# A change to a kernel

A Trainium2 kernel in raw Bass. Each change is traced through the code before it is run; then its result is given, and at the end why.

## The inputs

From the reference program:

~~~python
D_MODEL = 1024
BATCH = 1
SEQ = 512
DEPTH = 2
DEC_BATCH = 8
DEC_SEQ = 8
PAST_LEN = 4096
PAGE_SIZE = 128
CONV_WIDTH = 512
CONV_K = 3
RET_HEADS = 4
RET_DK = 128
RET_DV = 256
RET_QK_WIDTH = RET_HEADS * RET_DK
RET_V_WIDTH = RET_HEADS * RET_DV
RET_CHUNK = 128
MEM_LEN = 256
MEM_HEADS = 4
MEM_HEAD_DIM = 128
MEM_WIDTH = MEM_HEADS * MEM_HEAD_DIM
N_BRANCH = 3
D_FF = 4 * D_MODEL
ROPE_BASE = 10000.0
LN_EPS = 1e-5
GN_EPS = 1e-6
DEEPNORM_ALPHA = (2 * DEPTH) ** 0.25
DEEPNORM_BETA = (8 * DEPTH) ** -0.25
SPLITS = (CONV_WIDTH, CONV_WIDTH, CONV_WIDTH, RET_QK_WIDTH, RET_QK_WIDTH,
          RET_V_WIDTH, RET_V_WIDTH, MEM_WIDTH, N_BRANCH * D_MODEL)
IN_WIDTH = sum(SPLITS)
kernel_name = "hybrid_conv_retention_memory_deepnorm_step"
_drawn_inputs = setup_inputs
def setup_inputs(seed: int = 0) -> dict:
    key = jax.random.key(seed)
    ks = jax.random.split(key, 24)
    f32 = jnp.float32
    nrm = lambda k, shape, scale: jax.random.normal(k, shape, f32) * scale
    return {
        "x_prompt": nrm(ks[0], (BATCH, SEQ, D_MODEL), 1.0),
        "x_sample": nrm(ks[1], (DEC_BATCH, DEC_SEQ, D_MODEL), 1.0),
        "cache_mem_k": nrm(ks[2], (DEPTH, DEC_BATCH, MEM_LEN, MEM_HEADS, MEM_HEAD_DIM), 1.0),
        "cache_mem_v": nrm(ks[3], (DEPTH, DEC_BATCH, MEM_LEN, MEM_HEADS, MEM_HEAD_DIM), 1.0),
        "state_conv": nrm(ks[4], (DEPTH, DEC_BATCH, CONV_K - 1, CONV_WIDTH), 1.0),
        "state_ret": nrm(ks[5], (DEPTH, DEC_BATCH, RET_HEADS, RET_DK, RET_DV), RET_DK ** -0.5),
        "mem_prompt": nrm(ks[6], (BATCH, MEM_LEN, D_MODEL), 1.0),
        "w_in": nrm(ks[7], (DEPTH, D_MODEL, IN_WIDTH), D_MODEL ** -0.5),
        "b_gate": nrm(ks[8], (DEPTH, N_BRANCH * D_MODEL), 0.02),
        "conv_w": nrm(ks[9], (DEPTH, CONV_K, CONV_WIDTH), CONV_K ** -0.5),
        "ret_gn_g": 1.0 + nrm(ks[10], (DEPTH, RET_V_WIDTH), 0.02),
        "w_conv_out": nrm(ks[11], (DEPTH, CONV_WIDTH, D_MODEL), CONV_WIDTH ** -0.5),
        "w_ret_out": nrm(ks[12], (DEPTH, RET_V_WIDTH, D_MODEL), RET_V_WIDTH ** -0.5),
        "w_mem_out": nrm(ks[13], (DEPTH, MEM_WIDTH, D_MODEL), MEM_WIDTH ** -0.5),
        "w_out": nrm(ks[14], (DEPTH, D_MODEL, D_MODEL), DEEPNORM_BETA * D_MODEL ** -0.5),
        "w_mem_kv": nrm(ks[15], (DEPTH, D_MODEL, 2 * MEM_WIDTH), D_MODEL ** -0.5),
        "ln1_g": 1.0 + nrm(ks[16], (DEPTH, D_MODEL), 0.02),
        "ln1_b": nrm(ks[17], (DEPTH, D_MODEL), 0.02),
        "w_up": nrm(ks[18], (DEPTH, D_MODEL, D_FF), D_MODEL ** -0.5),
        "w_down": nrm(ks[19], (DEPTH, D_FF, D_MODEL), DEEPNORM_BETA * D_FF ** -0.5),
        "ln2_g": 1.0 + nrm(ks[20], (DEPTH, D_MODEL), 0.02),
        "ln2_b": nrm(ks[21], (DEPTH, D_MODEL), 0.02),
    }
def setup_inputs(seed=0):
    import zlib
    import numpy as np
    out = dict(_drawn_inputs(seed))
    spreads = {}
    factors = {'b_gate': 8.0, 'ret_gn_g': 8.0}
    for name, (base, spread) in spreads.items():
        noise = np.random.default_rng([zlib.crc32(name.encode()), seed]).standard_normal(out[name].shape)
        drawn = base * np.exp(spread * noise) if base else spread * noise
        out[name] = __import__('jax').numpy.asarray(drawn.astype(out[name].dtype))
    for name, factor in factors.items():
        out[name] = (out[name] * factor).astype(out[name].dtype)
    return out
~~~

## The kernel

This version passes the check below. Parts that the changes do not touch are left out, as marked.

~~~python
import numpy as np
import concourse.bass as bass
from concourse import mybir
F32 = mybir.dt.float32
F32R = mybir.dt.float32r
ALU = mybir.AluOpType
ACT = mybir.ActivationFunctionType
AX = mybir.AxisListType
DEPTH = 2
D = 1024
SEQ, NB, TS = 512, 8, 8
NS = NB * TS
N = NS + SEQ
HALF = N // 2
P = 128
KT = D // P
# ... lines 17 to 26 left out
PAD = NB * (TS + 2) + SEQ + 2
C_CB, C_CC, C_CH, C_RQ, C_MQ, C_GATE = 0, 512, 1024, 1536, 4608, 5120
# ... lines 29 to 34 stand in the diff
KV_RING = 5
SHIFT_TILES = 2
# ... lines 37 to 43 stand in the diff
K_QDP = K_DMS + H * NS
K_QDS = K_QDP + H * P
# ... lines 46 to 53 stand in the diff
for _c in range(NCH):
    SIDE[0] += [("sc", _c), ("kv", _c)]
# ... lines 56 to 74 left out
def layers(nc, xT, memT, kT_cache, v_cache, conv_state, ret_state, w_in, w_conv_out, w_ret_out,
# ... lines 76 to 78 left out
    def place(name, shape, dt, offset=None):
        size = 4 * int(np.prod(shape[1:]))
        if offset is None:
            offset, at[0] = at[0], at[0] + (size + 31) // 32 * 32
        return nc.alloc_sbuf_tensor_at(name, shape, dt, offset=offset)
    def here():
        return at[0]
    stage = place("stage", [P, 2, KT, 2 * P], F32)
    w_hi = place("w_hi", [P, RING, PIECE], F32R)
    w_lo = place("w_lo", [P, RING, PIECE], F32R)
    x_hi = place("x_hi", [P, KT, N], F32R)
    x_lo = place("x_lo", [P, KT, N], F32R)
    a_bhi = here()
    b_hi = place("b_hi", [P, KT, N], F32R)
    a_blo = here()
    b_lo = place("b_lo", [P, KT, N], F32R)
# ... lines 95 to 105 left out
    S = place("S", [P, H, DV], F32, a_r + 8192)
    on = place("on", [P, H, DV], F32, a_r + 12288)
    prod = place("prod", [P, 512], F32, a_r + 16384)
    a_g = here()
# ... lines 110 to 115 left out
    def c_at(name, shape, dt, first):
        return place(name, shape, dt, a_c + 4 * first)
# ... lines 118 to 149 left out
    s_raw = place("s_raw", [P, 4, HALF], F32, a_g)
    part = place("part", [P, 4, HALF], F32, a_g + 4 * 4 * HALF)
    relu_odd = place("relu_odd", [P, 2, N], F32, a_g + 4 * 8 * HALF)
    shift = c_at("shift", [P, N], F32, 9728)
    racc, dacc, sqacc, var = (place(n, [P, N], F32, a_g + 4 * N * i)
# ... lines 155 to 163 stand in the diff
    nb = place("nb", [P, 2, H], F32)
    rs = place("rs", [P, 2, H], F32)
# ... lines 166 to 176 left out
    def const3(first, a, b, p=P):
# ... lines 178 to 187 left out
    gp = nc.alloc_psum_tensor("gp", [P, 4, 512], F32)
    qb = nc.alloc_psum_tensor("qb", [P, 4, 512], F32)
    def pair(par):
        return gp[:, 2 * par:2 * par + 2, 0:HALF]
    COLS = (slice(0, HALF), slice(HALF, N))
    def halves(ap):
        return ap.rearrange("p (a b) -> p a b", a=2)
    sem = nc.alloc_semaphore
    split_done = sem("split_done")
    tile_done = sem("tile_done")
    pair_free = [sem(f"pair_free{i}") for i in range(2)]
    stage_full = [sem(f"stage_full{i}") for i in range(2)]
    hi_done = sem("hi_done")
# ... lines 201 to 204 left out
    table_in, vec_in, hist_in, mem_in = (sem(n) for n in ("table_in", "vec_in", "hist_in", "mem_in"))
    x_in = [[sem(f"x_in{h}_{p}") for p in range(KT // 2)] for h in range(2)]
    x_cast = [sem(f"x_cast{h}") for h in range(2)]
    rope_in = sem("rope_in")
# ... lines 209 to 254 left out
    s_made, s_high, s_split = sem("s_made"), sem("s_high"), sem("s_split")
    b12_in, t_made, t_high, t_split = sem("b12_in"), sem("t_made"), sem("t_high"), sem("t_split")
# ... lines 257 to 262 stand in the diff
        eng.wait_ge(side_full[bank], use(l, bank, tag))
    def drained(eng, l, bank, tag):
# ... lines 265 to 272 stand in the diff
        return sq[:, k % 2, COLS[h]]
    def seven_slot(w, n):
        return w[:, n // 2, n % 2 * 4 * P:(n % 2 + 1) * 4 * P].rearrange("p (k c) -> p k c", k=4)
    def value_rows(w, s, k):
        return w[:, s, k * 4 * P:(k + 1) * 4 * P]
    def value_bank(j, t):
# ... lines 279 to 294 stand in the diff
        return (relu, relu_odd)[p % 2]
# ... lines 296 to 298 left out
    def _(sp):
        def load(l, t, half, src, after=None):
            sp.wait_ge(split_done, l * TILES + (t + 2 if after is None else after))
            rows = src.shape[0] * src.shape[1] // P
            sp.dma_start(stage[:, half, 0:rows, :], src.rearrange("l (k p) c -> p (l k) c", p=P)).then_inc(stage_full[half], 16)
        def four(l, t, w, col, rows=slice(0, D), after=None):
            for i in range(2):
                load(l, t + 2 * i, i, w[bass.ds(l, 1), rows, bass.ds(col + i * 2 * P, 2 * P)], after)
        def value_loads(l, t, col):
            for s in range(RING):
                sp.wait_ge(split_done, l * TILES + t + (4 if t == T_RV else s + 1))
                for half in range(2):
                    src = w_in[bass.ds(l, 1), bass.ds(2 * s * P, 2 * P), bass.ds(col + half * 2 * P, 2 * P)]
# ... lines 312 to 353 left out
        for h in range(2):
            for k in range(KT):
                sp.wait_ge(y_ready[h], k + 1)
                sp.dma_start(yT[k * P:(k + 1) * P, COLS[h]], y[:, k, COLS[h]]).then_inc(y_out, 16)
        sp.wait_ge(y_out, 32 * KT)
        sp.wait_ge(km_out, 32 * DEPTH)
        sp.wait_ge(st_out, 16 * DEPTH)
        sp.wait_ge(tail_out, 16 * DEPTH)
        for i in range(STATE_RING):
            sp.wait_ge(s_out_done[i], 16 * state_loads(i) * DEPTH)
# ... lines 364 to 372 stand in the diff
                    pool.wait_ge(prod_done, 7 * behind[1] + min(2 * s + 2, 7))
                    if s == 1:
                        for i in (1, 0):
                            hidden_low(l, behind[0], 2, i)
                if s % 2 == 0 and not high_made:
                    pool.wait_ge(stage_full[s // 2], l * (TILES * 4) + first * 4 + 16)
                pool.sem_inc(split_begun, 1)
                nk = rows[s // 2]
                raw = stage[:, s // 2, 0:nk, (s % 2) * P:(s % 2 + 1) * P]
                hi, lo = (w[:, s, 0:nk * P].rearrange("p (k c) -> p k c", k=nk) for w in (w_hi, w_lo))
                if not high_made:
                    nc.gpsimd.tensor_scalar(hi, raw, 1.0, 1.0, ALU.mult, ALU.mult).then_inc(hi_done, 1)
                pool.wait_ge(hi_done, n + s + 1)
                for k in range(0, nk, 2):
                    ins = nc.gpsimd.tensor_tensor(lo[:, k:k + 2, :], raw[:, k:k + 2, :],
                                                  hi[:, k:k + 2, :].bitcast(F32), ALU.subtract)
                ins.then_inc(split_done, 1)
        def split_rows(l, first):
            n = l * TILES + first
            for s in range(RING):
                pool.wait_ge(tile_done, n + s + 1)
                pool.wait_ge(value_in[s], l * 64 + (first - T_RV) * 8 + 32)
                for k in range(2):
                    hi, lo = (value_rows(w, s, k).rearrange("p (a c) -> p a c", a=2) for w in (w_hi, w_lo))
                    raw = stage[:, :, 2 * s + k, :]
                    ins = nc.gpsimd.tensor_scalar(hi, raw, 1.0, 1.0, ALU.mult, ALU.mult)
                ins.then_inc(hi_done, 1)
                pool.wait_ge(hi_done, n + s + 1)
                for k in range(2):
                    hi, lo = (value_rows(w, s, k).rearrange("p (a c) -> p a c", a=2) for w in (w_hi, w_lo))
                    raw = stage[:, :, 2 * s + k, :]
                    for half in range(2):
                        ins = nc.gpsimd.tensor_tensor(lo[:, half, :], raw[:, half, :], hi[:, half, :].bitcast(F32),
                                                      ALU.subtract)
# ... lines 407 to 416 stand in the diff
                ins = nc.gpsimd.tensor_tensor(lo[:, k:k + 2, :], raw[:, k:k + 2, :], hi[:, k:k + 2, :].bitcast(F32),
# ... lines 418 to 426 stand in the diff
                split_rows(l, T_RV + j * RING)
            with pool.Fori(0, (T_KV - T_RG) // RING) as it:
# ... lines 429 to 440 left out
            for g in range(1, 4):
                for p in range(4):
# ... lines 443 to 445 left out
                    raw_low(l, g, p, 1)
# ... lines 447 to 458 stand in the diff
            pool.wait_ge(first_hi, q + 1)
            for k in (q % 4 * 2, q % 4 * 2 + 1):
                hi, lo = (w[:, q // 4 * 2:q // 4 * 2 + 2, k * P:(k + 1) * P] for w in (w_hi, w_lo))
# ... lines 462 to 464 left out
            if q % 4 == 3:
                pool.wait_ge(first_split, q + 1)
                pool.sem_inc(stage_full[q // 4], 16)
                pool.sem_inc(hi_done, 2)
# ... lines 469 to 472 left out
        for k in range(LAST_BY_POOL, KT):
            nc.gpsimd.tensor_tensor(r[:, k, COLS[1]], r[:, k, COLS[1]], racc[:, COLS[1]],
                                    ALU.subtract).then_inc(last_centred, 1)
    @block.tensor
    def _(pe):
        mm = nc.tensor.matmul
        pe.sem_inc(tile_done, RING)
        def turns(ks, by_half):
# ... lines 481 to 487 stand in the diff
            for at, (k, n, half) in enumerate(order):
# ... lines 489 to 495 stand in the diff
            last.then_inc(tile_done, 1)
        def half_product(l, t, part):
            i = t % 2
            if part == 0:
                pe.wait_ge(split_done, l * TILES + t + 1 + RING)
# ... lines 501 to 566 left out
        def tiles_of(buf, first=None):
# ... lines 568 to 579 left out
        def average(bank, rows, start=True, stop=True):
# ... lines 581 to 583 left out
        def norm_shift(l, x):
            pe.wait_ge(shift_sum, l * 2 + x + 1)
            for h in range(2):
                take(l, h, ("shift", x))
                average(h, racc[:, COLS[h]])
# ... lines 589 to 616 left out
        for l in range(DEPTH):
# ... lines 618 to 720 left out
            def sample_states(step, hp):
# ... lines 722 to 726 left out
                for h in (2 * hp, 2 * hp + 1):
                    for g in range(2):
                        rows = slice(g * GT, (g + 1) * GT)
# ... lines 730 to 733 left out
            def sample_turned():
                drained(pe, l, 2, ("o", "s"))
                take(l, 2, ("ot", "s"))
# ... lines 737 to 743 stand in the diff
            pe.wait_ge(v_ready, l * 5 + 5)
# ... lines 745 to 941 left out
            for i in range(4):
                product(l, T_WO + i, (T_WO + i) // 2, i, *M,
# ... lines 944 to 956 stand in the diff
                        for m, (w, x) in enumerate(((w_hi, hi), (w_hi, lo), (w_lo, hi))):
                            last = mm(gp[:, bank, 0:HALF], seven_slot(w, n)[:, k, :], x[k], start=(start and k == m == 0),
                                      stop=(k == 3 and m == 2), **({} if start else {"skip_group_check": True}))
                    last.then_inc(prod_done, 1)
                pe.wait_ge(raw_split, 3 * q + 1)
                pe.wait_ge(pair_free[0], l * (TILES // 2) + half_t + 1)
                one(0, a, rows_of(0, 0), True)
# ... lines 964 to 984 stand in the diff
                if first:
                    four_a(l, T_FF, ks_between=lambda: norm_stats(l, 0, 1))
                    four_b(l, T_FF, relu_a)
                    for i in range(4, 8):
                        product(l, T_FF + i, (T_FF + i) // 2, i, *X)
# ... lines 990 to 1000 stand in the diff
            for g in range(1, 4):
# ... lines 1002 to 1005 left out
    def _(act):
        act_fn = nc.scalar.activation
        for p in range(KT // 2):
            rows = slice(2 * p * P, (2 * p + 2) * P)
# ... lines 1010 to 1032 left out
        for l in range(DEPTH):
# ... lines 1034 to 1367 left out
            for j in range(4):
                tile_is_done(act, l, T_FF + j)
                act.wait_ge(hidden_a, l * 4 + j + 1)
                act_fn(relu4[:, j, :], gp[:, j, 0:HALF], ACT.Relu).then_inc(relu_in, 1)
                act.wait_ge(relu_in, l * 8 + j + 1)
                act.sem_inc(pair_free[j // 2], 1)
# ... lines 1374 to 1377 left out
            def sums_high(k):
                act.wait_ge(s_made, l * 4 + k + 1)
# ... lines 1380 to 1445 stand in the diff
        vec_ = nc.vector
        steps = [0]
# ... lines 1448 to 1460 left out
        for h in range(2):
            for k in range(KT):
                dve.wait_ge(x_cast[h], k + 1)
                vec_.tensor_tensor(x_lo[:, k, COLS[h]], r[:, k, COLS[h]], x_hi[:, k, COLS[h]].bitcast(F32),
                                   ALU.subtract).then_inc(x_ready[h], 1)
        dve.wait_ge(rope_in, 16)
        for h in range(2):
            dve.wait_ge(x_ready[h], 8)
        for l in range(DEPTH):
            dve.sem_clear(dve_step)
            steps[0] = 0
            def rotate(dst, pair_of, cols):
                link(vec_.tensor_tensor(pair_of[:, 0], pair_of[:, 0], table_sb[:, K_COS + cols.start:K_COS + cols.stop],
                                        ALU.mult))
# ... lines 1475 to 1480 stand in the diff
            for j in range(4):
                dve.wait_ge(rot_in, l * 8 + j + 1)
                rotate(qT[:, j], rot4[:, j], COLS[1]).then_inc(rot_done, 1)
            for i in range(4, 8):
                dve.wait_ge(rot_in, l * 8 + i + 1)
                rotate(kT[:, i - 4], rot[:, i % 2], slice(0, N)).then_inc(rot_done, 1)
# ... lines 1487 to 1561 left out
            def new_state(step, hp):
                for g in range(2):
                    filled(dve, l, g, ("kvs", 2 * step + hp))
                    for h in (2 * hp, 2 * hp + 1):
                        s = s_in(2 * step + g)[:, h, :]
                        ins = vec_.scalar_tensor_tensor(s, s, G_TS[h], qb[:, g, (h % 2) * DV:(h % 2 + 1) * DV],
                                                        ALU.mult, ALU.add)
# ... lines 1569 to 1575 stand in the diff
            group_norm(0, H)
# ... lines 1577 to 1803 left out
                def low(h, k):
                    if not last:
                        dve.wait_ge(xh_in[h], n * 8 + k + 1)
                        vec_.scalar_tensor_tensor(x_lo[:, k, COLS[h]], r[:, k, COLS[h]], vcol(b + k),
                                                  x_hi[:, k, COLS[h]].bitcast(F32), ALU.add,
                                                  ALU.subtract).then_inc(x_ready[h], 1)
# ... lines 1810 to 1899 left out
            def hidden(i, t, cols):
                link(vec_.tensor_tensor(t, t, t, ALU.mult))
                link(vec_.tensor_copy(b_hi[:, i, cols], t))
# ... lines 1903 to 1910 stand in the diff
                                             x_lo[:, 4 * i + k, :].bitcast(F32), ALU.add)
# ... lines 1912 to 1916 left out
                vec_.tensor_tensor(s_raw[:, 3, :], a12, s_raw[:, 1, :], ALU.subtract).then_inc(s_made, 1)
            def row_sums_low(k):
                dve.wait_ge(s_high, l * 4 + k + 1)
# ... lines 1920 to 1959 stand in the diff
            def up_projection(g):
                for p in range(4):
                    more = p < 3
# ... lines 1963 to 1976 left out
                    quarter_out(g, p, 3)
# ... lines 1978 to 1986 stand in the diff
                dve.wait_ge(relu_a, l * 4 + j + 1)
                hidden(j, relu4[:, j, :], COLS[0]).then_inc(hidden_a, 1)
            for j in range(4):
                dve.wait_ge(relu_in, l * 8 + j + 1)
                hidden(j, relu4[:, j, :], COLS[1]).then_inc(hid_ready, 1)
            for i in range(4, 8):
                dve.wait_ge(relu_in, l * 8 + i + 1)
                hidden(i, relu[:, i % 2, :], slice(0, N)).then_inc(hid_ready, 1)
            dve.wait_ge(r_ready, l * 8 + 8)
# ... lines 1996 to 2017 stand in the diff
                    dve.wait_ge(x_ready[h], l * 16 + 24)
# ... lines 2019 to 2053 left out
    ins = {
        "xT": c(np.concatenate([a["x_sample"].reshape(NS, D), a["x_prompt"].reshape(SEQ, D)]).T),
        "memT": c(a["mem_prompt"].reshape(ML, D).T),
        "kT_cache": c(a["cache_mem_k"].transpose(0, 1, 4, 3, 2).reshape(DEPTH, NB, P, H * ML)),
        "v_cache": c(a["cache_mem_v"].reshape(DEPTH, NB, ML, CW)),
        "conv_state": c(a["state_conv"].reshape(DEPTH, NB, 2, 4, P).transpose(0, 4, 3, 1, 2).reshape(DEPTH, P, 64)),
# ... lines 2060 to 2062 left out
        ins[w] = c(a[w])
# ... lines 2064 to 2082 left out
~~~

## The check

Each version is built for the chip and then run in the instruction-level simulator with its race detector on. The run must end, and the outputs must be finite and agree with the reference within bounds. A version can fail by a data race, a semaphore race, a deadlock, NaN or inf, wrong values, a read of memory that it has not written, or a refusal by the build. The simulator fills memory that was never written with NaN and refuses most reads of bytes that still belong to an earlier tile.

## Change 1, to the kernel above

~~~diff
--- before.py
+++ after.py
@@ -29,6 +29,7 @@
 T_RQK, T_RV, T_RG, T_RO, T_KV, T_MQ, T_CC, T_CH, T_CB = 0, 8, 16, 24, 40, 48, 52, 56, 60
 T_AM, T_WO, T_FF, TILES = 64, 96, 104, 168
 STATE_RING = 6
+PLAIN_TWO = ((1, 3), (0, 2))
 SEVEN = ((0, 0), (1, 0), (None, 1), (None, 2), (1, 1), (None, 3), (None, 4))
 GRP = NB // 2
 GT = GRP * TS
@@ -37,7 +38,8 @@
 LAST_BY_POOL = 3
 RING = 4
 PIECE = KT * P
-K_COS = 0
+K_MEAN = 0
+K_COS = K_MEAN + P
 K_SIN = K_COS + N
 K_DMP = K_SIN + N
 K_DMS = K_DMP + H * P
@@ -46,8 +48,7 @@
 K_KDP = K_QDS + H * NS
 K_KDS = K_KDP + H
 K_ID = K_KDS + H * GRP
-K_MEAN = K_ID + P
-K_ALL = K_MEAN + P
+K_ALL = K_ID + P
 V_BG, V_GN, V_CONV, V_LG1, V_LB1, V_LG2, V_LB2 = 0, 24, 32, 44, 52, 60, 68
 V_ALL = 76
 SIDE = [[("v", 0)], [("v", 1)], [("v", 1)], [("v", 1)]]
@@ -155,9 +156,16 @@
                               for i, n in enumerate(("racc", "dacc", "sqacc", "var")))
     sq_more = place("sq_more", [P, HALF], F32, a_g + 16 * N)
     sq = place("sq", [P, 2, N], F32, a_g + 20 * N)
+    a_table = here() + 4 * K_COS
     table_sb = place("table_sb", [P, K_ALL], F32)
+    tmp = place("tmp", [P, 2, N], F32)
+    place("h_rest", [P, 1192], F32)
+    h_four = place("h_four", [P, 4, 4, HALF], F32R, a_table)
+    h_more = place("h_more", [P, 2, HALF], F32R, a_table + 4 * 16 * HALF)
+    assert a_table + 4 * 18 * HALF <= here()
+    h_sum = c_at("h_sum", [P, 4, HALF], F32R, 2 * N + 32 * HALF)
+    h_end = place("h_end", [P, 2, HALF], F32R, a_g + 4 * 12 * HALF)
     vec = place("vec", [P, V_ALL], F32)
-    tmp = place("tmp", [P, 2, N], F32)
     hist = place("hist", [P, H, NB, 2], F32)
     tail = place("tail", [P, H, 2 * (NB + 1)], F32)
     mx = place("mx", [P, 2, H], F32)
@@ -257,6 +265,8 @@
     raw_high, raw_split = sem("raw_high"), sem("raw_split")
     prod_done, part_in, quarter_made = sem("prod_done"), sem("part_in"), sem("quarter_made")
     act_made, act_high = sem("act_made"), sem("act_high")
+    h_pool, h_dve, h_high, h_split = sem("h_pool"), sem("h_dve"), sem("h_high"), sem("h_split")
+    down_part, down_added = sem("down_part"), sem("down_added")
     hid_ready = sem("hid_ready")
     km_out, st_out, tail_out, y_out = sem("km_out"), sem("st_out"), sem("tail_out"), sem("y_out")
     def filled(eng, l, bank, tag):
@@ -265,8 +275,28 @@
         eng.wait_ge(side_free[bank], use(l, bank, tag) + 1)
     def tile_is_done(eng, l, t):
         eng.wait_ge(tile_done, l * TILES + t + 1 + RING)
-    def pair_no(l, g, p):
+    def up_no(l, g, p):
         return (l * 3 + g - 1) * 4 + p
+    def down_no(l, g, p):
+        return (l * 2 + g - 1) * 3 + p - 1
+    def hidden_no(l, g, p):
+        return (l * 2 + g - 1) * 4 + p
+    def pair_no(l, g, p, down=False):
+        return l * 18 + 7 * (g - 1) + (p + 3 if down else p)
+    def first_tile(g, p, down=False):
+        return T_FF + 16 * g + (8 if down else 0) + 2 * p
+    def other_bank(g, p, down=False):
+        return (0, 3)[(p + (1 if down else 0) + (1 if g == 2 else 0)) % 2]
+    def high_sums(k):
+        return x_hi[:, 0:4, COLS[1]] if k == 3 else h_four[:, k, :, :]
+    def low_sums(k):
+        if k == 3:
+            return ((0, h_more[:, :, :]), (2, h_end[:, :, :]))
+        return ((0, (h_four[:, 3, :, :], h_sum[:, :, :], x_lo[:, 0:4, COLS[1]])[k]),)
+    def low_sum(k, i):
+        if k == 3:
+            return (h_more if i < 2 else h_end)[:, i % 2, :]
+        return low_sums(k)[0][1][:, i, :]
     def square_of(h, k):
         if h == 1 and k >= 6:
             return var[:, COLS[1]] if k == 6 else sq_more[:, :]
@@ -279,16 +309,17 @@
         if j == 0:
             return gp[:, t - 1, :] if t else qb[:, 0, :]
         return (gp[:, 3, :], qb[:, 2, :], qb[:, 3, :], qb[:, 1, :], gp[:, 2, :])[t]
-    def quarter(p, k_half, column):
-        return stage[:, p % 2, 4 * k_half:4 * k_half + 4, column * P:(column + 1) * P]
-    def pair_landed(eng, l, g, p):
-        t = T_FF + 16 * g + 2 * p
+    def quarter(p, k_half, column, down=False):
+        rows = slice(k_half, KT, 2) if down else slice(4 * k_half, 4 * k_half + 4)
+        return stage[:, p % 2, rows, column * P:(column + 1) * P]
+    def pair_landed(eng, l, g, p, down=False):
+        t = first_tile(g, p, down)
         eng.wait_ge(stage_full[p % 2], l * (TILES * 4) + (t - t % 4) * 4 + 16)
-    def seven_free(eng, l, g, p, n):
-        if p == 0:
-            tile_is_done(eng, l, T_FF + 16 * g - 4 + n // 2)
+    def seven_free(eng, l, g, p, n, down=False):
+        if (down and p == 1 and n < 4) or (not down and p == 0 and g == 1):
+            tile_is_done(eng, l, first_tile(g, p, down) - (2 if down else 4) + n // 2)
         else:
-            eng.wait_ge(prod_done, 7 * pair_no(l, g, p - 1) + n + 1)
+            eng.wait_ge(prod_done, 7 * (pair_no(l, g, p, down) - 1) + n + 1)
     def t_sum(i):
         return qb[:, i, :].rearrange("p (k c) -> p k c", k=4)
     def relu_of(p):
@@ -364,9 +395,9 @@
     @block.gpsimd
     def _(pool):
         pool.sem_inc(split_done, RING)
-        def split_four(l, first, rows=(KT, KT), high_made=False, behind=None):
+        def split_four(l, first, rows=(KT, KT), high_made=False, behind=None, slots=RING):
             n = l * TILES + first
-            for s in range(RING):
+            for s in range(slots):
                 if behind is None:
                     pool.wait_ge(tile_done, n + s + 1)
                 else:
@@ -407,10 +438,10 @@
                 ins.then_inc(split_done, 1)
             for half in range(2):
                 pool.sem_inc(stage_full[half], 16)
-        def raw_low(l, g, p, i):
+        def raw_low(l, g, p, i, down=False):
             n = (0, 1, 4)[i]
-            q = pair_no(l, g, p)
-            raw = quarter(p, *SEVEN[n])
+            q = pair_no(l, g, p, down)
+            raw = quarter(p, *SEVEN[n], down)
             hi, lo = seven_slot(w_hi, n), seven_slot(w_lo, n)
             pool.wait_ge(raw_high, 3 * q + i + 1)
             for k in (0, 2):
@@ -418,9 +449,28 @@
                                               ALU.subtract)
             ins.then_inc(raw_split, 1)
         def hidden_low(l, g, p, i):
-            pool.wait_ge(act_high, 2 * pair_no(l, g, p) + 2 - i)
+            pool.wait_ge(act_high, 2 * up_no(l, g, p) + 2 - i)
             nc.gpsimd.tensor_tensor(b_lo[:, 2 * p + i, :], relu_of(p)[:, i, :], b_hi[:, 2 * p + i, :].bitcast(F32),
                                     ALU.subtract).then_inc(hid_ready, 1)
+        def hidden_sums(l, g, p):
+            t, no = relu_of(p), hidden_no(l, g, p)
+            (a11, a12), (a21, a22) = ([t[:, i, COLS[h]] for i in range(2)] for h in range(2))
+            pool.wait_ge(act_made, 2 * up_no(l, g, p) + 2)
+            if g == 1 and p == 0:
+                pool.wait_ge(s_split, l * 4 + 4)
+            if no:
+                pool.wait_ge(h_split, no)
+            minus = nc.gpsimd.tensor_tensor
+            minus(s_raw[:, 0, :], a21, a22, ALU.add).then_inc(h_pool, 1)
+            pool.wait_ge(h_pool, 3 * no + 1)
+            minus(s_raw[:, 1, :], s_raw[:, 0, :], a11, ALU.subtract).then_inc(h_pool, 1)
+            pool.wait_ge(h_pool, 3 * no + 2)
+            minus(s_raw[:, 3, :], a12, s_raw[:, 1, :], ALU.subtract).then_inc(h_pool, 1)
+        def pair_split(l, g, p, down):
+            pool.wait_ge(raw_split, 3 * pair_no(l, g, p, down) + 3)
+            pool.wait_ge(t_made, 4 * pair_no(l, g, p, down) + 4)
+            pool.sem_inc(hi_done, 2)
+            pool.sem_inc(split_done, 2)
         def layer(l, last):
             split_four(l, RING)
             for j in range(2):
@@ -447,12 +497,20 @@
                     if p >= 2:
                         hidden_low(l, g, p - 2, 0)
                     raw_low(l, g, p, 2)
-                    pool.wait_ge(raw_split, 3 * pair_no(l, g, p) + 3)
-                    pool.wait_ge(t_made, 4 * pair_no(l, g, p) + 4)
-                    pool.sem_inc(hi_done, 2)
-                    pool.sem_inc(split_done, 2)
-                split_four(l, T_FF + 16 * g + 8, behind=(g, pair_no(l, g, 3)))
-                split_four(l, T_FF + 16 * g + 12)
+                    pair_split(l, g, p, False)
+                    if p >= 2 and g < 3:
+                        hidden_sums(l, g, p - 2)
+                if g == 3:
+                    split_four(l, T_FF + 16 * g + 8, behind=(g, pair_no(l, g, 3)))
+                    split_four(l, T_FF + 16 * g + 12)
+                    continue
+                split_four(l, T_FF + 16 * g + 8, behind=(g, pair_no(l, g, 3)), slots=2)
+                hidden_sums(l, g, 2)
+                hidden_sums(l, g, 3)
+                for p in range(1, 4):
+                    for i in range(3):
+                        raw_low(l, g, p, i, True)
+                    pair_split(l, g, p, True)
             if not last:
                 split_four(l, TILES, high_made=True)
         for q in range(KT):
@@ -481,7 +539,7 @@
             if by_half:
                 return [(k, n, half) for half in range(2) for k in ks for n in range(3)]
             return [(k, n, half) for k in ks for n in range(3) for half in range(2)]
-        def product(l, t, half_t, i, hi, lo, nk=KT, wait_k=None, within=None, by_half=False):
+        def product(l, t, half_t, i, hi, lo, nk=KT, wait_k=None, within=None, by_half=False, banks=None):
             pe.wait_ge(split_done, l * TILES + t + 1 + RING)
             pe.wait_ge(pair_free[i % 2], l * (TILES // 2) + half_t + 1)
             order, last = turns(range(nk), by_half), None
@@ -489,7 +547,8 @@
                 if wait_k is not None and n == half == 0:
                     wait_k(k)
                 w, x = ((w_hi, hi), (w_hi, lo), (w_lo, hi))[n]
-                last = mm(gp[:, 2 * (i % 2) + half, 0:HALF], w[:, i % 4, k * P:(k + 1) * P], x(k, half),
+                bank = 2 * (i % 2) + half if banks is None else banks[half]
+                last = mm(gp[:, bank, 0:HALF], w[:, i % 4, k * P:(k + 1) * P], x(k, half),
                           start=(k == n == 0), stop=(k == nk - 1 and n == 2))
                 if within is not None and at == len(order) // 2 - 1:
                     within()
@@ -737,7 +796,7 @@
                 for n in range(4):
                     last = transpose(qb[:, 2, n * P:(n + 1) * P], on[:, n // 2, (n % 2) * P:(n % 2 + 1) * P])
                 last.then_inc(side_full[2], 1)
-            pe.wait_ge(table_in, 16)
+            pe.wait_ge(table_in, 16 * (l + 1))
             pe.wait_ge(rot_done, l * 8 + 8 + 2)
             scores(0)
             swish(0, 0)
@@ -944,13 +1003,22 @@
                         wait_k=(lambda k: pe.wait_ge(m_ready, l * 8 + k + 1)) if i == 0 else None,
                         within=(lambda: norm_shift(l, 0)) if i == SHIFT_TILES else None)
             closing_four(l, T_WO + 4, 0, *M)
-            def seven_products(g, p):
-                q, half_t = pair_no(l, g, p), (T_FF + 16 * g + 2 * p) // 2
-                a, b, c = (0, 3)[p % 2], 2, 1
+            def seven_products(g, p, down=False):
+                q, half_t = pair_no(l, g, p, down), first_tile(g, p, down) // 2
+                a, b, c = other_bank(g, p, down), 2, 1
                 def rows_of(k_half, half):
+                    if down:
+                        return [[x[:, 2 * k + k_half, COLS[half]] for k in range(4)] for x in (b_hi, b_lo)]
                     return [[x[:, 4 * k_half + k, COLS[half]] for k in range(4)] for x in (x_hi, x_lo)]
                 def rows_sum(i):
+                    if down:
+                        return [[high_sums(k)[:, i, :] for k in range(4)], [low_sum(k, i) for k in range(4)]]
                     return [[x[:, i, k, :] for k in range(4)] for x in (s_hi, s_lo)]
+                def kept(up_parts, sem_down, count):
+                    if down:
+                        pe.wait_ge(sem_down, count)
+                    else:
+                        pe.wait_ge(part_in, 4 * up_no(l, g, p) + up_parts)
                 def one(n, bank, rows, start):
                     hi, lo = rows
                     for k in range(4):
@@ -964,21 +1032,27 @@
                 pe.wait_ge(raw_split, 3 * q + 2)
                 pe.wait_ge(pair_free[1], l * (TILES // 2) + half_t + 1)
                 one(1, b, rows_of(1, 0), True)
-                if g == 1 and p == 0:
+                if g == 1 and p == 0 and not down:
                     pe.wait_ge(s_split, l * 4 + 4)
+                if down and p == 1:
+                    pe.wait_ge(h_split, hidden_no(l, g, 3) + 1)
                 pe.wait_ge(t_split, 4 * q + 1)
                 one(2, c, rows_sum(0), True)
                 pe.wait_ge(t_split, 4 * q + 2)
-                pe.wait_ge(part_in, 4 * q + 1)
+                d = down_no(l, g, p)
+                kept(1, down_added, 8 * d + 1)
                 one(3, a, rows_sum(1), False)
                 pe.wait_ge(raw_split, 3 * q + 3)
-                pe.wait_ge(part_in, 4 * q + 2)
+                kept(2, down_part, 2 * d + 1)
                 one(4, c, rows_sum(3), False)
                 pe.wait_ge(t_split, 4 * q + 3)
-                pe.wait_ge(part_in, 4 * q + 3)
+                kept(3, down_part, 2 * d + 2)
                 one(5, a, rows_sum(2), False)
                 pe.wait_ge(t_split, 4 * q + 4)
-                pe.wait_ge(quarter_made, 4 * q + 1)
+                if down:
+                    pe.wait_ge(down_added, 8 * d + 2)
+                else:
+                    pe.wait_ge(quarter_made, 4 * up_no(l, g, p) + 1)
                 one(6, b, rows_of(1, 1), True)
                 pe.sem_inc(tile_done, 2)
             def mlp(g, first=False, last=False):
@@ -990,11 +1064,16 @@
                 else:
                     for p in range(4):
                         seven_products(g, p)
-                for i in range(4 if last else 8):
+                seven = g in (1, 2)
+                for i in range(4 if last else 2 if seven else 8):
                     product(l, g * 16 + T_FF + 8 + i, g * 8 + (T_FF + 8 + i) // 2, i, *B,
                             wait_k=(lambda k: pe.wait_ge(hid_ready, l * 32 + g * 8 + (k + 1 if first else k // 2 * 2 + 2)
-                                                         + 2)) if i == 0 else None, by_half=(g > 0 and i == 1),
-                            within=(lambda: norm_shift(l, 1)) if last and i == SHIFT_TILES else None)
+                                                         + 2)) if i == 0 else None, by_half=(last and i == 1),
+                            within=(lambda: norm_shift(l, 1)) if last and i == SHIFT_TILES else None,
+                            banks=PLAIN_TWO[i] if g == 2 else None)
+                if seven:
+                    for p in range(1, 4):
+                        seven_products(g, p, True)
                 if last:
                     closing_four(l, TILES - 4, 1, *B)
             mlp(0, first=True)
@@ -1380,66 +1459,105 @@
                 if k:
                     act.wait_ge(s_split, l * 4 + k)
                 act_fn(s_hi[:, :, k, :], s_raw[:, :, :], ACT.Copy).then_inc(s_high, 1)
-            def raw_to_bank(g, p):
-                q = pair_no(l, g, p)
-                pair_landed(act, l, g, p)
+            def raw_to_bank(g, p, down=False):
+                q = pair_no(l, g, p, down)
+                pair_landed(act, l, g, p, down)
                 if q:
                     act.wait_ge(t_split, 4 * q - 1)
-                act_fn(t_sum(2), quarter(p, 0, 1), ACT.Copy).then_inc(b12_in, 1)
-            def seven_high(g, p, n):
-                q = pair_no(l, g, p)
-                seven_free(act, l, g, p, n)
+                act_fn(t_sum(2), quarter(p, 0, 1, down), ACT.Copy).then_inc(b12_in, 1)
+            def seven_high(g, p, n, down=False):
+                q = pair_no(l, g, p, down)
+                seven_free(act, l, g, p, n, down)
                 k_half, i = SEVEN[n]
                 if k_half is not None:
-                    act_fn(seven_slot(w_hi, n), quarter(p, k_half, i), ACT.Copy).then_inc(raw_high, 1)
+                    act_fn(seven_slot(w_hi, n), quarter(p, k_half, i, down), ACT.Copy).then_inc(raw_high, 1)
                 else:
-                    act.wait_ge(t_made, 4 * q + i)
+                    act.wait_ge(t_made, 4 * q + (4 if down and p == 1 else i))
                     act_fn(seven_slot(w_hi, n), t_sum((0, 1, 2, 3)[i - 1]), ACT.Copy).then_inc(t_high, 1)
-            def keep_part(q, n, bank, i):
-                act.wait_ge(prod_done, 7 * q + n + 1)
+            def keep_part(g, p, n, bank, i):
+                q = up_no(l, g, p)
+                act.wait_ge(prod_done, 7 * pair_no(l, g, p) + n + 1)
                 if q:
                     act.wait_ge(quarter_made, 4 * (q - 1) + 4)
+                if g > 1 and p == 0:
+                    act.wait_ge(down_added, 8 * down_no(l, g - 1, 3) + 8)
                 act_fn(part[:, i, :], gp[:, bank, 0:HALF], ACT.Copy).then_inc(part_in, 1)
+            def keep_down(g, p, n, bank, i):
+                d = down_no(l, g, p)
+                act.wait_ge(prod_done, 7 * pair_no(l, g, p, True) + n + 1)
+                act.wait_ge(quarter_made, 4 * up_no(l, g, 3) + 4)
+                if p > 1:
+                    act.wait_ge(down_added, 8 * (d - 1) + 8)
+                act_fn(part[:, i, :], gp[:, bank, 0:HALF], ACT.Copy).then_inc(down_part, 1)
+            def hidden_sums_high(g, p):
+                no = hidden_no(l, g, p)
+                act.wait_ge(h_pool, 3 * no + 3)
+                act.wait_ge(h_dve, no + 1)
+                act_fn(high_sums(p), s_raw[:, :, :], ACT.Copy).then_inc(h_high, 1)
             def hidden_high(g, p, i):
-                q = pair_no(l, g, p)
+                q = up_no(l, g, p)
                 act.wait_ge(act_made, 2 * q + 2 - i)
                 act_fn(b_hi[:, 2 * p + i, :], relu_of(p)[:, i, :], ACT.Copy).then_inc(act_high, 1)
             for g in range(1, 4):
                 if g == 1:
                     sums_high(0)
                     sums_high(1)
-                raw_to_bank(g, 0)
-                if g == 1:
+                    raw_to_bank(g, 0)
                     sums_high(2)
-                for n in range(7):
-                    if g == 1 and n == 6:
-                        sums_high(3)
-                    seven_high(g, 0, n)
+                    for n in range(7):
+                        if n == 6:
+                            sums_high(3)
+                        seven_high(g, 0, n)
+                if g == 3 and l < DEPTH - 1:
+                    act.wait_ge(prod_done, 7 * pair_no(l, 2, 3, True) + 7)
+                    act.dma_start(table_sb[:, K_COS:K_DMP], table[:, K_COS:K_DMP]).then_inc(rope_in, 16)
+                    act.dma_start(table_sb[:, K_DMP:K_ALL], table[:, K_DMP:K_ALL]).then_inc(table_in, 16)
                 for p in range(4):
-                    q, a, more = pair_no(l, g, p), (0, 3)[p % 2], p < 3
+                    a, more = other_bank(g, p), p < 3
                     if more:
                         raw_to_bank(g, p + 1)
-                    keep_part(q, 0, a, 0)
+                    keep_part(g, p, 0, a, 0)
                     if more:
                         seven_high(g, p + 1, 0)
                     if p:
                         hidden_high(g, p - 1, 0)
                     if more:
                         seven_high(g, p + 1, 1)
-                    keep_part(q, 2, 1, 1)
+                    keep_part(g, p, 2, 1, 1)
                     if more:
                         seven_high(g, p + 1, 2)
-                    keep_part(q, 3, a, 2)
+                    keep_part(g, p, 3, a, 2)
+                    if p >= 2 and g < 3:
+                        hidden_sums_high(g, p - 2)
                     if more:
                         seven_high(g, p + 1, 3)
                         seven_high(g, p + 1, 4)
-                    keep_part(q, 5, a, 3)
+                    keep_part(g, p, 5, a, 3)
                     if more:
                         seven_high(g, p + 1, 5)
                     hidden_high(g, p, 1)
                     if more:
                         seven_high(g, p + 1, 6)
                 hidden_high(g, 3, 0)
+                if g == 3:
+                    continue
+                raw_to_bank(g, 1, True)
+                hidden_sums_high(g, 2)
+                hidden_sums_high(g, 3)
+                for n in range(7):
+                    seven_high(g, 1, n, True)
+                for p in range(1, 4):
+                    a, after = other_bank(g, p, True), (g, p + 1, True) if p < 3 else (g + 1, 0, False)
+                    def next_high(n):
+                        seven_high(*after[:2], n, after[2])
+                    raw_to_bank(*after)
+                    next_high(0)
+                    next_high(1)
+                    keep_down(g, p, 2, 1, 1)
+                    next_high(2)
+                    keep_down(g, p, 3, a, 2)
+                    for n in range(3, 7):
+                        next_high(n)
             norm(1, (lambda j: rot_first_half(l + 1, j)) if l < DEPTH - 1 else (lambda j: None))
     @block.vector
     def _(dve):
@@ -1475,6 +1593,8 @@
                 link(vec_.tensor_tensor(pair_of[:, 1], pair_of[:, 1], table_sb[:, K_SIN + cols.start:K_SIN + cols.stop],
                                         ALU.mult))
                 return vec_.tensor_tensor(dst[:, cols], pair_of[:, 0], pair_of[:, 1], ALU.add)
+            if l:
+                dve.wait_ge(rope_in, 16 * (l + 1))
             for j in range(4):
                 dve.wait_ge(rot_a, l * 4 + j + 1)
                 rotate(qT[:, j], rot4[:, j], COLS[0]).then_inc(rot_a_done, 1)
@@ -1569,7 +1689,7 @@
                     ins.then_inc(side_free[g], 1)
             link(vec_.memset(S[:, :, :], 0.0))
             dve.wait_ge(rot_done, l * 8 + 8 + 2)
-            dve.wait_ge(table_in, 16)
+            dve.wait_ge(table_in, 16 * (l + 1))
             decays(0)
             spread(0, H)
             state(0)
@@ -1903,8 +2023,12 @@
                 return vec_.tensor_tensor(b_lo[:, i, cols], t, b_hi[:, i, cols].bitcast(F32), ALU.subtract)
             def down(g, m):
                 tile_is_done(dve, l, g * 16 + T_FF + 8 + m)
-                vec_.tensor_tensor(halves(r[:, m, :]), halves(r[:, m, :]), pair(m % 2),
-                                   ALU.add).then_inc(pair_free[m % 2], 1)
+                if g == 2:
+                    for half, bank in enumerate(PLAIN_TWO[m]):
+                        ins = vec_.tensor_tensor(r[:, m, COLS[half]], r[:, m, COLS[half]], gp[:, bank, 0:HALF], ALU.add)
+                else:
+                    ins = vec_.tensor_tensor(halves(r[:, m, :]), halves(r[:, m, :]), pair(m % 2), ALU.add)
+                ins.then_inc(pair_free[m % 2], 1)
             def row_sums(k):
                 for i in range(2):
                     ins = vec_.tensor_tensor(x_sum[:, i, :], x_hi[:, 4 * i + k, :].bitcast(F32),
@@ -1920,40 +2044,92 @@
                 vec_.tensor_tensor(s_lo[:, :, k, :], s_raw[:, :, :], s_hi[:, :, k, :].bitcast(F32),
                                    ALU.subtract).then_inc(s_split, 1)
                 dve.wait_ge(s_split, l * 4 + k + 1)
-            def weight_sum(g, p, i):
-                q = pair_no(l, g, p)
+            def weight_sum(g, p, i, down=False):
+                q = pair_no(l, g, p, down)
                 minus = vec_.tensor_tensor
                 if i == 1:
-                    pair_landed(dve, l, g, p)
+                    pair_landed(dve, l, g, p, down)
                     dve.wait_ge(b12_in, q + 1)
-                    ins = minus(t_sum(0), t_sum(2), quarter(p, 0, 0), ALU.subtract)
+                    ins = minus(t_sum(0), t_sum(2), quarter(p, 0, 0, down), ALU.subtract)
                 elif i == 2:
-                    ins = minus(t_sum(1), quarter(p, 1, 1), t_sum(0), ALU.subtract)
+                    ins = minus(t_sum(1), quarter(p, 1, 1, down), t_sum(0), ALU.subtract)
                 elif i == 3:
-                    ins = minus(t_sum(2), quarter(p, 1, 1), t_sum(2), ALU.subtract)
+                    ins = minus(t_sum(2), quarter(p, 1, 1, down), t_sum(2), ALU.subtract)
                 else:
-                    ins = minus(t_sum(3), quarter(p, 1, 0), t_sum(1), ALU.subtract)
+                    ins = minus(t_sum(3), quarter(p, 1, 0, down), t_sum(1), ALU.subtract)
                 ins.then_inc(t_made, 1)
                 dve.wait_ge(t_made, 4 * q + i)
-            def sum_low(g, p, i):
-                q, n = pair_no(l, g, p), (2, 3, 5, 6)[i - 1]
+            def sum_low(g, p, i, down=False):
+                q, n = pair_no(l, g, p, down), (2, 3, 5, 6)[i - 1]
                 dve.wait_ge(t_high, 4 * q + i)
                 vec_.tensor_tensor(seven_slot(w_lo, n), t_sum(i - 1), seven_slot(w_hi, n).bitcast(F32),
                                    ALU.subtract).then_inc(t_split, 1)
+            def hidden_sum(g, p):
+                t, no = relu_of(p), hidden_no(l, g, p)
+                dve.wait_ge(act_made, 2 * up_no(l, g, p) + 2)
+                if no:
+                    dve.wait_ge(h_split, no)
+                vec_.tensor_tensor(s_raw[:, 2, :], t[:, 0, COLS[0]], t[:, 0, COLS[1]], ALU.subtract).then_inc(h_dve, 1)
+            def hidden_sums_low(g, p):
+                no = hidden_no(l, g, p)
+                dve.wait_ge(h_high, no + 1)
+                for first, lo in low_sums(p):
+                    many = slice(first, first + lo.shape[1])
+                    ins = vec_.tensor_tensor(lo, s_raw[:, many, :], high_sums(p)[:, many, :].bitcast(F32), ALU.subtract)
+                ins.then_inc(h_split, 1)
             def quarter_out(g, p, which):
-                q = pair_no(l, g, p)
-                t, a = relu_of(p), (0, 3)[p % 2]
+                q, u = pair_no(l, g, p), up_no(l, g, p)
+                t, a = relu_of(p), other_bank(g, p)
                 n, parts, i, bank, column, half = ((2, 1, 0, 2, 0, 0), (5, 3, 2, 1, 1, 0),
                                                    (6, 4, 1, a, 1, 1), (7, 4, 3, 2, 0, 1))[which]
                 if which == 0:
                     dve.wait_ge(hid_ready, l * 32 + g * 8 + max(2 * p - 2, 0) + 2)
+                    if (g, p) > (1, 1) and (g, p) < (3, 2):
+                        no = hidden_no(l, g, p - 2) if p >= 2 else hidden_no(l, g - 1, p + 2)
+                        dve.wait_ge(h_pool, 3 * no + 3)
+                        dve.wait_ge(h_dve, no + 1)
                 dve.wait_ge(prod_done, 7 * q + n)
-                dve.wait_ge(part_in, 4 * q + parts)
+                dve.wait_ge(part_in, 4 * u + parts)
                 vec_.tensor_tensor(t[:, column, COLS[half]], part[:, i, :], gp[:, bank, 0:HALF],
                                    ALU.add).then_inc(quarter_made, 1)
-                dve.wait_ge(quarter_made, 4 * q + which + 1)
+                dve.wait_ge(quarter_made, 4 * u + which + 1)
                 if which % 2:
                     dve.sem_inc(pair_free[which // 2], 1)
+            def quarter_added(g, p, which):
+                q, d, a = pair_no(l, g, p, True), down_no(l, g, p), other_bank(g, p, True)
+                n, parts, column, half, bank = ((1, 0, 0, 0, a), (2, 0, 0, 0, 2), (3, 1, 1, 1, None), (4, 2, 1, 0, None),
+                                                (5, 2, 1, 0, 1), (6, 2, 1, 1, a), (6, 2, 0, 1, a), (7, 2, 0, 1, 2))[which]
+                rows = r[:, 2 * p + column, COLS[half]]
+                dve.wait_ge(prod_done, 7 * q + n)
+                if parts:
+                    dve.wait_ge(down_part, 2 * d + parts)
+                src = part[:, parts, :] if bank is None else gp[:, bank, 0:HALF]
+                vec_.tensor_tensor(rows, rows, src, ALU.add).then_inc(down_added, 1)
+                dve.wait_ge(down_added, 8 * d + which + 1)
+                if which in (4, 7):
+                    dve.sem_inc(pair_free[which // 5], 1)
+            def down_pair(g, p):
+                after = (g, p + 1, True) if p < 3 else (g + 1, 0, False)
+                def made(i):
+                    weight_sum(*after[:2], i, after[2])
+                def low(i):
+                    sum_low(*after[:2], i, after[2])
+                made(1)
+                quarter_added(g, p, 0)
+                quarter_added(g, p, 1)
+                low(1)
+                made(2)
+                made(3)
+                quarter_added(g, p, 2)
+                low(2)
+                made(4)
+                quarter_added(g, p, 3)
+                quarter_added(g, p, 4)
+                quarter_added(g, p, 5)
+                quarter_added(g, p, 6)
+                low(3)
+                quarter_added(g, p, 7)
+                low(4)
             def squared(p, i):
                 t = relu_of(p)[:, i, :]
                 vec_.scalar_tensor_tensor(t, t, 0.0, t, ALU.max, ALU.mult).then_inc(act_made, 1)
@@ -1978,9 +2154,14 @@
                     squared(p, 0)
                     if more:
                         sum_low(g, p + 1, 4)
+                    if g < 3:
+                        if p >= 2:
+                            hidden_sums_low(g, p - 2)
+                        if p in (0, 2):
+                            hidden_sum(g, p // 2)
                 dve.wait_ge(hid_ready, l * 32 + g * 8 + 6 + 2)
                 for i in (1, 0):
-                    dve.wait_ge(act_high, 2 * pair_no(l, g, 3) + 2 - i)
+                    dve.wait_ge(act_high, 2 * up_no(l, g, 3) + 2 - i)
                     vec_.tensor_tensor(b_lo[:, 6 + i, :], relu_odd[:, i, :], b_hi[:, 6 + i, :].bitcast(F32),
                                        ALU.subtract).then_inc(hid_ready, 1)
             for j in range(4):
@@ -1996,22 +2177,36 @@
             for g in range(4):
                 if g:
                     up_projection(g)
-                if g < 3:
+                if g == 0:
                     for m in range(KT):
                         down(g, m)
-                        if g == 0:
-                            (row_sums_low if m % 2 else row_sums)(m // 2)
+                        (row_sums_low if m % 2 else row_sums)(m // 2)
                         if m == 4:
-                            weight_sum(g + 1, 0, 1)
+                            weight_sum(1, 0, 1)
                         elif m == 5:
-                            sum_low(g + 1, 0, 1)
-                            weight_sum(g + 1, 0, 2)
-                            weight_sum(g + 1, 0, 3)
-                            sum_low(g + 1, 0, 2)
-                            weight_sum(g + 1, 0, 4)
+                            sum_low(1, 0, 1)
+                            weight_sum(1, 0, 2)
+                            weight_sum(1, 0, 3)
+                            sum_low(1, 0, 2)
+                            weight_sum(1, 0, 4)
                         elif m == 6:
-                            sum_low(g + 1, 0, 3)
-                    sum_low(g + 1, 0, 4)
+                            sum_low(1, 0, 3)
+                    sum_low(1, 0, 4)
+                elif g < 3:
+                    hidden_sum(g, 2)
+                    hidden_sums_low(g, 2)
+                    hidden_sum(g, 3)
+                    hidden_sums_low(g, 3)
+                    weight_sum(g, 1, 1, True)
+                    down(g, 0)
+                    weight_sum(g, 1, 2, True)
+                    weight_sum(g, 1, 3, True)
+                    weight_sum(g, 1, 4, True)
+                    down(g, 1)
+                    for i in range(1, 5):
+                        sum_low(g, 1, i, True)
+                    for p in range(1, 4):
+                        down_pair(g, p)
             norm(1, lambda m: None)
             if l < DEPTH - 1:
                 for h in range(2):
~~~

### Trace

1. Hunks, in order.
- `PLAIN_TWO`: `gp` banks for the two plain tiles of g=2.
- `K_MEAN` moves to column 0.
- `h_four`, `h_more` alias `table_sb`, `tmp`, `h_rest`; new `h_sum`, `h_end`.
- Six new semaphores.
- `pair_no` counts 18 pairs a layer; `up_no`, `down_no`, `hidden_no`, `other_bank`, `high_sums`, `low_sums`.
- `quarter`, `pair_landed`, `seven_free` take `down`.
- Pool: `slots`, `hidden_sums` into `s_raw`, down pairs.
- PE: `banks`, `table_in` per layer, down `seven_products`.
- ACT: `keep_down`, `hidden_sums_high`, table reload at g=3.
- DVE: `rope_in` and `table_in` per layer, `down`, `hidden_sum`, `hidden_sums_low`, `quarter_added`, `down_pair`.

2. Does the assert hold? HALF=288, N=576, H=4. `K_COS` to `K_ALL`: 576+576+512+256+512+256+4+16+128 = 2836 words. `table_sb` is 11856 bytes, padded to 11872 (+4 words). 2836+4+1152+1192 = 5184 = 18·288, so `<=` holds with equality. Growth is 4768 bytes; the total cannot be formed. `h_end` takes 12..14 HALF of `a_g`, above `relu_odd` (8..12) and ending where `sq` ends. `h_sum` starts at word 10368, past `shift` (9728..10304); the size of `a_c` is left out.

3. Counts. `pair_no` for l=0: up g=1 0..3, down 4..6, up g=2 7..10, down 11..13, g=3 14..17; l=1 starts at 18. Each pair gets one `raw_to_bank`, seven `seven_high`, four `weight_sum`, three `raw_low`; (2,0) and (3,0) get their ACT and DVE share through `after = (g + 1, 0, False)`. `part_in` and `quarter_made` are waited by `up_no`, four per up pair. `hi_done`, `split_done`, `tile_done`: 2 plain + 3·2 = 8 per down group, unchanged. These agree.

4. `pool.sem_inc(split_begun, 1)` sits inside `for s in range(slots)`, and `pair_split` does not raise it: 12 fewer increments a layer. Any waits on `split_begun` would stand in left-out lines. Also left out: the first load of `table_sb[:, 0:128]`, the host table, and the users of `tmp`.

5. Algebra. `s_raw` holds S1=a21+a22, S2=S1−a11, S3=a11−a21 (DVE), S4=a12−S2. Rows `slice(k_half, KT, 2)` match `x[:, 2 * k + k_half]`. Products: a=P1, b=P2, c=P5, a+=P6, c+=S4·B22, a+=P7, b=A22·(B21−T2). `quarter_added`: which 0,1 give P1+P2; 3,4 give (P1+P6)+(P5+P3); 2,5 give P5+U3; 6,7 give U3+P4. All four quarters are the Winograd sums.

6. Banks. g=1: up p=3 has a=3; plain tile 0 uses 0,1 behind `pair_free[0]` (bank 1 read), tile 1 uses 2,3 behind `pair_free[1]`. Down a = 0,3,0, then (2,0) takes 3. g=2: up p=3 has a=0, so tile 0 takes (1,3) and tile 1 (0,2); down a = 3,0,3, then (3,0) takes 0. Down p=1 waits for `half_t + 1`, one above the plain tiles, met by `down(g, 0)` and `down(g, 1)`; each frees the bank written next. No two consecutive pairs share a.

7. Inside a down pair, does PE accumulate onto a bank being read? n=3 waits `down_added` 8d+1, n=4 `down_part` 2d+1, n=5 2d+2, n=6 `down_added` 8d+2. `pair_free[0]` rises after which 4 and `pair_free[1]` after which 7, each behind the wait on its own `down_added`. ACT's read of bank 1 precedes DVE's through `down_part`. `part[:, 1]`, `part[:, 2]` are guarded by `quarter_made` and `8 * (d - 1) + 8`, and `keep_part` of (g,0) waits for `down_added`. Each added DVE instruction has at most one PSUM input; the added Pool instructions touch SBUF only.

8. Weight slots. Down p=1, n<4 waits for tiles +8 and +9, which read ring slots 0 and 1; n≥4 waits for the up pair's `prod_done`. `pair_landed` for tiles +10, +12, +14 gives halves 1,0,1 and bases +8, +12, +12, as `four` loads them. In `qb`, DVE makes all four sums of down p=1 before the lows, and ACT waits `4 * q + 4`, so its read of bank 0 cannot meet `weight_sum` 2.

9. Hidden sums, cycle? g=1, no=0: DVE `hidden_sum(1,0)` closes trip p=0. Pool `hidden_sums(1,0)` follows `pair_split` of p=2, which needs only ACT and DVE work of trip p=1. `quarter_out(1,2,0)` then passes `h_pool` 3. ACT copies in trip 2, DVE raises `h_split` 1, `hidden_sum(1,1)` follows, Pool reaches `h_pool` 6, and `quarter_out(1,3,0)` passes. For no=2,3 the chain Pool/DVE, `h_high`, `h_split` needs no plain product. `seven_high` n=2 needs tile +9 and `t_made` 4q+4, both ahead of `sum_low` on DVE. In `down_pair`, `low(1)` needs product 3, `low(2)` product 4 (after which 0), `low(3)` product 6; all are reachable. No cycle appears.

10. Overwritten operands. `high_sums(3)` and `low_sums(2)` land in `x_hi`/`x_lo[:, 0:4, COLS[1]]`. Up pairs read `rows_of(0,0)`, `(1,0)`, `(1,1)` only; `row_sums` ran in g=0. `relu` is rewritten at (2,0), (2,1), (3,0), (3,1) only after `h_pool` and `h_dve` of (g−1, p+2). `s_raw` is rewritten after `h_split` no, and first after `s_split`. The g=2 rewrite of `h_four` follows a `keep_part` wait on a later `prod_done`; the Trainium skill, "TensorE: Matmul & The Clock Gate", states that matmuls finish in program order, so the down reads of g=1 are over. The same order covers `b_hi`. PE reads the sums after `h_split` `hidden_no(l, g, 3) + 1`, each under the name that wrote it.

11. Table reload. `act.wait_ge(prod_done, 7 * pair_no(l, 2, 3, True) + 7)` is 98 for l=0, the last PE read of `h_four`; DVE's reads precede it through `h_split`. The DMAs rewrite `K_COS:K_ALL` as `table_sb`, one semaphore each, 16 to 32. DVE waits for `rope_in` 32 and both PE and DVE for `table_in` 32. Columns 0..127 lie below `a_table` and survive.

12. Weighing. The printed lines show no certain fault: counts, banks, algebra and wait chains close. What stays open rests on unseen lines: any waits on `split_begun` (a hang in layer 1), the first load of the mean columns, SBUF room. The riskiest printed access is the reload DMA over `h_four`, closed by the `prod_done` wait of step 11 and the three waits at `16 * (l + 1)`. The forecast is a pass, with moderate confidence.

Verdict before the run: it passes the check (chance of passing: 55 in 100).

### Result

The version passed the check. It also gave the right result on a Trainium2 chip.

## Why change 1 passed

A near version failed with a data race:

~~~text
PsumBankConflict: PSUM bank conflict (core 0): DVE READ(qb) and the earlier Activation READ(qb) both use PSUM bank 4, partitions 0-31, and nothing orders them: the earlier instruction is Activation instruction #343 and engine DVE is only synchronized with Activation instructions through #340.
Prior Instruction I-19833 : ACT Activation wait:S[t_made]>=17 out=[dt.float32r@w_hi_50_set+1024:[[4096, 128], [1, 512]]] in=[dt.float32@qb_set:[[2048, 128], [1, 512]], 0, 1, 0] func=ActivationFunctionType.Copy  update:S[t_high]++1
[cut]
~~~

From that version to this one:

~~~diff
--- before.py
+++ after.py
@@ -30,4 +30,5 @@
 T_AM, T_WO, T_FF, TILES = 64, 96, 104, 168
 STATE_RING = 6
+PLAIN_TWO = ((1, 3), (0, 2))
 SEVEN = ((0, 0), (1, 0), (None, 1), (None, 2), (1, 1), (None, 3), (None, 4))
 GRP = NB // 2
@@ -287,8 +288,4 @@
     def other_bank(g, p, down=False):
         return (0, 3)[(p + (1 if down else 0) + (1 if g == 2 else 0)) % 2]
-    def plain_banks(g, m):
-        if g == 2:
-            return slice(1, 4, 2) if m % 2 == 0 else slice(0, 3, 2)
-        return slice(2 * (m % 2), 2 * (m % 2) + 2)
     def high_sums(k):
         return x_hi[:, 0:4, COLS[1]] if k == 3 else h_four[:, k, :, :]
@@ -1074,5 +1071,5 @@
                                                          + 2)) if i == 0 else None, by_half=(last and i == 1),
                             within=(lambda: norm_shift(l, 1)) if last and i == SHIFT_TILES else None,
-                            banks=((1, 3), (0, 2))[i] if g == 2 else None)
+                            banks=PLAIN_TWO[i] if g == 2 else None)
                 if seven:
                     for p in range(1, 4):
@@ -1476,5 +1473,5 @@
                     act_fn(seven_slot(w_hi, n), quarter(p, k_half, i, down), ACT.Copy).then_inc(raw_high, 1)
                 else:
-                    act.wait_ge(t_made, 4 * q + i)
+                    act.wait_ge(t_made, 4 * q + (4 if down and p == 1 else i))
                     act_fn(seven_slot(w_hi, n), t_sum((0, 1, 2, 3)[i - 1]), ACT.Copy).then_inc(t_high, 1)
             def keep_part(g, p, n, bank, i):
@@ -2027,6 +2024,10 @@
             def down(g, m):
                 tile_is_done(dve, l, g * 16 + T_FF + 8 + m)
-                vec_.tensor_tensor(halves(r[:, m, :]), halves(r[:, m, :]), gp[:, plain_banks(g, m), 0:HALF],
-                                   ALU.add).then_inc(pair_free[m % 2], 1)
+                if g == 2:
+                    for half, bank in enumerate(PLAIN_TWO[m]):
+                        ins = vec_.tensor_tensor(r[:, m, COLS[half]], r[:, m, COLS[half]], gp[:, bank, 0:HALF], ALU.add)
+                else:
+                    ins = vec_.tensor_tensor(halves(r[:, m, :]), halves(r[:, m, :]), pair(m % 2), ALU.add)
+                ins.then_inc(pair_free[m % 2], 1)
             def row_sums(k):
                 for i in range(2):
~~~

The tightest place is the first down pair of a group. There DVE issues `weight_sum(g, 1, 1, True)` through `weight_sum(g, 1, 4, True)` before any `sum_low`, so no `t_high` wait separates them from ScalarE. `act.wait_ge(t_made, 4 * q + (4 if down and p == 1 else i))` holds ScalarE's reads of `qb` back until all four sums are done.

The near version waited `4 * q + i`. For l=0, g=1, `pair_no` is 4, so i=1 gives the `t_made>=17` of I-19833, which copies `t_sum(0)` into `seven_slot` 2 (`w_hi` +1024). PSUM bank 4 is `qb` bank 0, after the four banks of `gp`. The DVE instruction is cut from the message; by the code it is `weight_sum` 2, the only DVE read of `t_sum(0)` after `t_made` 17 that has no `t_high` wait before it. The passing version waits for 20.

The rule comes from the Trainium skill, "PSUM — Partial Sum Buffer": two engines on one bank and quadrant at once raise a collision error, read against read included. The message agrees. The near version on a chip: not run.

The wait `4 * q + i` also stood in the earlier kernel. For the first pair of a group, `sum_low(g + 1, 0, 1)` waited on `t_high` before `weight_sum(g + 1, 0, 2)`. `down_pair` keeps that order with `low(1)` before `made(2)`.

The trace in hindsight. The forecast was right. Step 8 decided it, closing the `qb` read with `4 * q + 4`; step 12 ranked the table reload above it.

Step 9, "needs only ACT and DVE work of trip p=1", is false: slot 4 of pair 2 also needs PE, `prod_done` 7·1+4+1 = 12.

Step 11, "98 … the last PE read of `h_four`", is false: 98 is `one(6, b, rows_of(1, 1), True)`; the last read is `one(5, a, rows_sum(2), False)`, count 97, which the wait covers.

Steps 2 and 4 rested on left-out lines. The build and the run settle SBUF room, the mean columns and the users of `tmp`.

To carry over. When a change regroups DVE work so that a wait no longer stands between two of its PSUM reads, list every other engine that reads the same bank and quadrant in that window. Check that one of its waits still covers the later DVE read, since two reads collide as well.
